# A change to a kernel

A Trainium2 kernel in raw Bass. Each change is traced through the code before it is run; then its result is given, and at the end why.

## The inputs

From the reference program:

~~~python
D_MODEL = 1024
BATCH = 1
SEQ = 2048
DEPTH = 1
HEAD_DIM = 64
ATTN_GROUPS = ((128, 1), (512, 4), (2048, 16))
N_ATTN_GROUPS = len(ATTN_GROUPS)
HEADS_PER_GROUP = 8
N_ATTN_HEADS = N_ATTN_GROUPS * HEADS_PER_GROUP
ATTN_OUT_WIDTH = HEADS_PER_GROUP * HEAD_DIM
QKV_WIDTH = 3 * N_ATTN_HEADS * HEAD_DIM
BLOCK = 128
REL_BUCKETS = 32
REL_MAX_DIST = 2048
SSM_WIDTH = D_MODEL // 2
SSM_GROUP = 16
SSM_GROUPS = SSM_WIDTH // SSM_GROUP
SSM_STATE = 64
IN_WIDTH = QKV_WIDTH + SSM_WIDTH + 2 * D_MODEL
N_EXPERTS = 32
TOP_K = 4
D_FF = D_MODEL
SWIGLU_LIMIT = 7.0
SWIGLU_ALPHA = 1.702
EPS = 1e-6
kernel_name = "hybrid_dilated_attn_s5_moe_block"
~~~

The reference program's inputs, by name, type and shape:

~~~text
x: float32 [1, 2048, 1024]
g_mix: float32 [1, 1024]
w_in: float32 [1, 1024, 7168]
q_gain: float32 [1, 3, 64]
k_gain: float32 [1, 3, 64]
rel_bias: float32 [32, 24]
ssm_a_re: float32 [1, 32, 64]
ssm_a_im: float32 [1, 32, 64]
ssm_log_dt: float32 [1, 32]
ssm_b_re: float32 [1, 32, 64, 16]
ssm_b_im: float32 [1, 32, 64, 16]
ssm_c_re: float32 [1, 32, 16, 64]
ssm_c_im: float32 [1, 32, 16, 64]
ssm_d: float32 [1, 512]
w_glu: float32 [1, 512, 512]
b_glu: float32 [1, 512]
w_attn_proj: float32 [1, 512, 1024]
w_ssm_proj: float32 [1, 512, 1024]
w_out: float32 [1, 1024, 1024]
g_ffn: float32 [1, 1024]
w_router: float32 [1, 1024, 32]
b_router: float32 [1, 32]
w_gate_up: float32 [1, 32, 1024, 2048]
b_gate_up: float32 [1, 32, 2048]
w_down: float32 [1, 32, 1024, 1024]
b_down: float32 [1, 32, 1024]
~~~

## The kernel

This version passes the check below. Parts that the changes do not touch are left out, as marked.

~~~python
from contextlib import ExitStack
import numpy as np
import concourse.bass as bass
from concourse import mybir
ALU = mybir.AluOpType
ACT = mybir.ActivationFunctionType
AX = mybir.AxisListType
F32 = mybir.dt.float32
F32R = mybir.dt.float32r
I32 = mybir.dt.int32
U32 = mybir.dt.uint32
ds = bass.ds
P = 128
D = 1024
KD = D // P
S = 2048
NT = S // P
DH = 64
GROUPS = ((128, 1), (512, 4), (2048, 16))
HG = 8
AW = HG * DH
# ... lines 22 to 24 left out
CH = 512
NCH = S // CH
NBLK = CH // P
# ... lines 28 to 33 left out
PAIRS = SG // 2
# ... lines 35 to 40 left out
LARGE, MIDDLE, SMALL = 384, 320, 256
# ... lines 42 to 47 left out
class Tools:
# ... lines 49 to 56 left out
    def sem(self, name):
        self.taken.append(self.nc.alloc_semaphore(f"{self.tag}_{name}"))
        return self.taken[-1]
    def give_back(self):
        for sem in self.cleared:
            self.nc.release_semaphore(sem)
        Tools.used = Tools.used + self.taken
    def clear_used(self, pool):
        for sem in Tools.used:
            pool.sem_clear(sem)
        self.cleared, Tools.used = Tools.used, []
    def sems(self, names):
        return [self.sem(n) for n in names.split()]
class Steps:
    def __init__(self, eng, sem, base=0):
        self.eng, self.sem, self.base, self.n = eng, sem, base, 0
    def __call__(self, ins):
        self.n += 1
        ins.then_inc(self.sem, 1)
        self.eng.wait_ge(self.sem, self.base + self.n)
def stop_until(eng, sem, value, tick):
    eng.wait_ge(sem, value)
# ... lines 79 to 83 left out
        t_ = Tools(nc, ctx, "cst")
# ... lines 85 to 97 left out
def project(nc, x, g_row, w_in, ident, ssm, rel_bias, onehot, prm, rho, s5_d, rows_d, rep_d, u_d, qkv_d, gate_d,
            pads, fills):
    XR, RAW, RING, OR, OB = 3, 4, 9, 3, 6
# ... lines 101 to 107 left out
    BP = 4
# ... lines 109 to 120 left out
    with ExitStack() as ctx:
        t_ = Tools(nc, ctx, "prj")
        hh, hl = (t_.sb(n, [P, KD, S], F32R) for n in ("hh", "hl"))
        raw = [t_.sb(f"raw{r}", [P, AW]) for r in range(RAW)]
        wh, wl = (t_.sb(n, [P, RING, AW], F32R) for n in ("wh", "wl"))
        xt = [t_.sb(f"x{r}", [P, D]) for r in range(XR)]
        gb = t_.sb("gb", [P, D])
        sq = t_.sb("sq", [P, AW])
        ot = [t_.sb(f"o{r}", [P, AW]) for r in range(OR)]
# ... lines 130 to 133 left out
        hss, hms, hrms, hrstd = (t_.sb(n, [P, 2, HG]) for n in ("hss", "hms", "hrms", "hrstd"))
        pt = [t_.ps(f"t{h}") for h in range(2)]
# ... lines 136 to 141 stand in the diff
            "g_in ss_ready ms_ready rms_ready rstd_ready h_ready turned hh_ready hl_ready wh_ready wl_ready "
            "w_free mm o_ready summed sq_ready hss_ready hms_ready hrms_ready hrstd_ready")
        tab_out = [t_.sem(f"tab_out{z}") for z in range(2)]
# ... lines 145 to 148 left out
        cpad_out = [t_.sem(f"cpad_out{z}") for z in range(2)]
# ... lines 150 to 165 left out
        hot = [t[0:BUCKETS + 1, at:at + STEPS_W] for t, at in ((xt[0], 128), (xt[1], 0), (xt[1], 512))]
        rows = [t[0:HG, at:at + STEPS_W] for t, at in ((xt[2], 0), (xt[2], 512), (gb, 0))]
# ... lines 168 to 170 left out
        inm = [place(xt[2], 2 * W * z, 2, W) for z in range(2)]
        itmp = [place(gb, W * n, TS, SC) for n in range(2)]
# ... lines 173 to 178 stand in the diff
        def splits_at(m, t):
            if m + 1 == NM:
                return []
            first = (m + 1) * KD
            return [first] if t == 5 else list(range(first + 1, first + KD)) if t == NT - 1 else []
        with nc.Block() as block:
            @block.gpsimd
            def _(pool):
# ... lines 187 to 193 left out
                def output_map(p):
# ... lines 195 to 198 left out
                    flat = lambda t: t.rearrange("p j c -> p (j c)")
# ... lines 200 to 204 left out
                    pool.tensor_tensor(cpad[z][:, 1, :], flat(ctmp[0]), flat(ctmp[1]), ALU.add).then_inc(cpad_ready, 1)
                    pool.wait_ge(cpad_ready, p + 1)
                def input_map(p):
# ... lines 208 to 210 left out
                    flat = lambda t: t.rearrange("p j c -> p (j c)")
# ... lines 212 to 216 left out
                    pool.tensor_tensor(inm[z][:, 1, :], flat(itmp[0]), flat(itmp[1]), ALU.add).then_inc(inm_ready, 1)
# ... lines 218 to 224 left out
            def _(sp):
# ... lines 226 to 234 stand in the diff
                    sp.dma_start(xt[b % XR][:, :], x[b * P:(b + 1) * P, :]).then_inc(x_in[b % XR], 16)
                def store(n):
                    m, t = divmod(n, NT)
                    kind, _, where = mats[m]
                    sp.wait_ge(o_ready, n + 1)
                    if kind == GATE:
                        f, c = divmod(t, NCH)
                        dst = gate_d[:, where * (AW // P) + f, c * CH:(c + 1) * CH]
                    elif kind == U:
                        dst = u_d[t * P:(t + 1) * P, :]
                    else:
                        dst = qkv_d[where[0], t * P:(t + 1) * P, where[1], :]
                    sp.dma_start(dst, ot[n % OR][:, :]).then_inc(o_out[n % OR], 16)
# ... lines 248 to 272 left out
                def store_rows():
                    sp.wait_ge(rows_saved, NG)
# ... lines 275 to 285 stand in the diff
                    for t in range(NT):
# ... lines 287 to 289 left out
                        if n:
                            store(n - 1)
                        ahead = min(NS, (m + 1) * KD + RAW + (0 if t < 6 else 1))
# ... lines 293 to 329 left out
                for r in range(OR):
                    sp.wait_ge(o_out[r], 16 * len(range(r, NM * NT, OR)))
            @block.tensor
            def _(pe):
                def turn(b):
                    pe.wait_ge(h_ready, b + 1)
                    for h in range(2):
                        if b:
                            pe.wait_ge(hl_ready, 2 * (b - 1) + h + 1)
                        for k in range(4):
                            last = pe.transpose(pt[h][:, k * P:(k + 1) * P],
                                                xt[b % XR][:, (4 * h + k) * P:(4 * h + k + 1) * P], ident[:, :])
                        last.then_inc(turned, 1)
# ... lines 343 to 360 left out
                turn(0)
# ... lines 362 to 368 stand in the diff
                        if n >= OB:
# ... lines 370 to 375 stand in the diff
                                f, c = divmod(t, NCH)
                                cols, toks = slice(f * P, (f + 1) * P), slice(c * CH, (c + 1) * CH)
                                pairs = ((wh[:, s % RING, cols], hh[:, k, toks]), (wh[:, s % RING, cols], hl[:, k, toks]),
                                         (wl[:, s % RING, cols], hh[:, k, toks]))
                            else:
                                toks = slice(t * P, (t + 1) * P)
                                pairs = ((hh[:, k, toks], wh[:, s % RING, :]), (hh[:, k, toks], wl[:, s % RING, :]),
                                         (hl[:, k, toks], wh[:, s % RING, :]))
# ... lines 384 to 400 left out
            def _(act):
                act.dma_start(gb[:, :], on_rows(g_row, P)).then_inc(g_in, 16)
                def square(b):
                    act.wait_ge(x_in[b % XR], 16 * (b // XR) + 16)
                    if b >= 2:
                        act.wait_ge(ms_ready, b - 1)
                    for h in range(2):
                        if b or h:
                            act.wait_ge(ss_ready, 2 * b + h)
                        act.activation(sq[:, :], xt[b % XR][:, h * AW:(h + 1) * AW], ACT.Square,
                                       accum_out=ss[:, 2 * (b % 2) + h:2 * (b % 2) + h + 1]).then_inc(ss_ready, 1)
                def root(b):
                    act.wait_ge(ms_ready, b + 1)
                    act.activation(rms[:, b % 2:b % 2 + 1], ms[:, b % 2:b % 2 + 1], ACT.Sqrt).then_inc(rms_ready, 1)
                def high(b):
                    for h in range(2):
                        act.wait_ge(turned, 2 * b + h + 1)
# ... lines 418 to 431 stand in the diff
                    if kind == Q:
# ... lines 433 to 437 left out
                        act.activation(hrms[:, i % 2, :], hms[:, i % 2, :], ACT.Sqrt).then_inc(hrms_ready, 1)
# ... lines 439 to 457 stand in the diff
                        if n:
                            leave(n - 1)
                        for s in splits_at(m, t):
                            split(s)
# ... lines 462 to 467 left out
                leave(NM * NT - 1)
# ... lines 469 to 475 stand in the diff
                        dve.wait_ge(rms_ready, b - 1)
                    tt(ms[:, z], ss[:, 2 * (b % 2):2 * (b % 2) + 1], ss[:, 2 * (b % 2) + 1:2 * (b % 2) + 2],
# ... lines 478 to 483 stand in the diff
                    if b == 0:
                        dve.wait_ge(g_in, 16)
                    stt(xt[b % XR][:, :], xt[b % XR][:, :], rstd[:, z], gb[:, :], ALU.mult, ALU.mult).then_inc(h_ready, 1)
                def low(b):
                    for h in range(2):
                        part = (slice(None), slice(4 * h, 4 * h + 4), slice(b * P, (b + 1) * P))
                        dve.wait_ge(hh_ready, 2 * b + h + 1)
                        tt(hl[part], pt[h][:, :].rearrange("p (k n) -> p k n", k=4), hh[part].bitcast(F32),
# ... lines 492 to 498 stand in the diff
                        return
# ... lines 500 to 509 left out
                    if n >= OR:
                        dve.wait_ge(o_out[n % OR], 16 * (n // OR))
# ... lines 512 to 524 left out
                def square(re, im, a, b, t):
                    tt(t[0], a, a, ALU.mult)
                    tt(t[1], b, b, ALU.mult)
                    go(tt(t[2], a, b, ALU.mult))
                    tt(re, t[0], t[1], ALU.subtract)
                    go(tsc(im, t[2], 2.0, None, ALU.mult))
# ... lines 531 to 628 left out
                def save_pair(p):
# ... lines 630 to 639 left out
                    go_on(tt(skip, skip, dsk[:, p:p + 1].to_broadcast([2 * SC, SC]), ALU.mult))
                    tt(first_[:, 0:SC], first_[:, 0:SC], skip, ALU.add).then_inc(first_saved, 1)
# ... lines 642 to 655 stand in the diff
                            leave(n - 1)
                        if (m, t - 1) in pair_at:
                            save_pair(pair_at[m, t - 1])
                        for s in splits_at(m, t):
                            split(s)
# ... lines 661 to 672 left out
def s5(nc, u_d, ident, rho, s5_d, y_out):
    tab_d, cpad_d, inT_d, first_d = s5_d
    BP = 4
    NB = PAIRS // BP
# ... lines 677 to 679 left out
    with ExitStack() as ctx:
        t_ = Tools(nc, ctx, "s5")
# ... lines 682 to 698 left out
        tok_in = [t_.sem(f"tok_in{f}") for f in range(NB)]
        tab_in, map_in, cpad_in, f_in, y_stored = ([t_.sem(f"{n}{z}") for z in range(2)] for n in (
# ... lines 701 to 705 left out
        with nc.Block() as block:
            @block.sync
            def _(sp):
# ... lines 709 to 730 left out
                def store(b):
                    sp.wait_ge(o_saved, 4 * (b + 1))
                    sp.dma_start(y_out[:, b, :], yT[b % 2][:, :]).then_inc(y_stored[b % 2], 16)
# ... lines 734 to 739 left out
                load_outputs(1)
# ... lines 741 to 749 stand in the diff
            @block.gpsimd
# ... lines 751 to 837 left out
            def _(act):
                def save_inputs(p):
# ... lines 840 to 843 left out
                    act.activation(u8[b % 2][:, q, :, :, :].rearrange("p h k n -> p (h k) n"), ps_t[:, :, :],
                                   ACT.Copy).then_inc(u8_ready, 1)
                def save_states(b, n):
# ... lines 847 to 849 left out
                    act.activation(xs[:, 2 * n:2 * n + 2, :, :], ps_x[n][:, :, :, :], ACT.Copy).then_inc(x_saved, 1)
# ... lines 851 to 869 left out
            def _(dve):
                tt, stt = dve.tensor_tensor, dve.scalar_tensor_tensor
                go = Steps(dve, step_v)
                def scan(b):
# ... lines 874 to 889 left out
                    dve.tensor_tensor_scan(flat(z_out), flat(decay), flat(z_in), 0.0, ALU.mult, ALU.add).then_inc(scanned, 1)
# ... lines 891 to 905 left out
                def flat(t):
                    return t[:, :, :, :].rearrange("p r q n -> p (r q n)")
# ... lines 908 to 934 left out
def attention(nc, qkv_d, q_gain, k_gain, rep_d, ident, pieces, spare, att_d):
    NB, PR = 6, 3
# ... lines 937 to 943 left out
    with ExitStack() as ctx:
        t_ = Tools(nc, ctx, "att")
# ... lines 946 to 956 left out
        raw = [t_.sb(f"raw{r}", [P, 2 * AW]) for r in range(PR)]
# ... lines 958 to 961 left out
        blk_in = [t_.sem(f"blk_in{r}") for r in range(NB)]
        ao_out = [t_.sem(f"ao_out{z}") for z in range(AO)]
        raw_in = [t_.sem(f"raw_in{r}") for r in range(PR)]
        bias_in = [t_.sem(f"bias_in{g}") for g in range(len(GROUPS))]
        (gain_in, gain_ready, high, low, zeros, q_turned, q_ready, k_turned, k_ready, k_kept, s_mm, s_read, p_ready, t_mm, pt_ready, pv_mm,
         o_saved) = t_.sems("gain_in gain_ready high low zeros q_turned q_ready k_turned k_ready k_kept s_mm s_read p_ready t_mm "
# ... lines 968 to 973 left out
        with nc.Block() as block:
            @block.sync
            def _(sp):
# ... lines 977 to 979 left out
                def load(n):
                    g, row, step, _ = blocks[n]
                    if n >= NB:
                        sp.wait_ge(pv_mm, PB * (n - NB + 2))
                    sp.dma_start(blk[n % NB][:, :, :], qkv_d[g, row:row + (P - 1) * step + 1:step, :, :]).then_inc(
# ... lines 985 to 996 left out
                for n in range(NBL):
                    if n + NB - 1 < NBL:
                        load(n + NB - 1)
                    if n % 2 == 0 and n // 2 < len(pieces):
                        r = n // 2
                        if r >= PR:
                            sp.wait_ge(low, r - PR + 1)
                        sp.dma_start(raw[r % PR][:, :], pieces[r][0]).then_inc(raw_in[r % PR], 16)
# ... lines 1005 to 1011 left out
            def _(pool):
# ... lines 1013 to 1015 left out
                for n in range(NBL):
# ... lines 1017 to 1021 left out
                    if n % 2 and n // 2 < len(pieces):
                        r = n // 2
                        _, h, l = pieces[r]
                        pool.wait_ge(raw_in[r % PR], 16 * (r // PR) + 16)
                        pool.tensor_copy(h, raw[r % PR][:, :]).then_inc(high, 1)
                        pool.wait_ge(high, r + 1)
                        pool.tensor_tensor(l, raw[r % PR][:, :], h.bitcast(F32), ALU.subtract).then_inc(low, 1)
            @block.tensor
            def _(pe):
                def turn_q(n):
                    pe.wait_ge(blk_in[n % NB], 16 * (n // NB) + 16)
# ... lines 1033 to 1093 left out
            def _(act):
                act.wait_ge(zeros, 2)
                def save_q(n):
                    act.wait_ge(q_turned, n + 1)
                    for e in range(2):
                        rows = slice(DH * e, DH * e + DH)
                        act.activation(qz[n % 2][rows, e:HG:2, :], qk[rows, :, :], ACT.Copy).then_inc(q_ready, 1)
# ... lines 1101 to 1110 left out
                def save_o(n):
                    act.wait_ge(pv_mm, PB * (n + 1))
                    act.activation(ao[n % AO][:, :, 0:DH], ob[n % 2][:, :].rearrange("p (h d) -> p h d", h=HG),
                                   ACT.Copy).then_inc(o_saved, 1)
# ... lines 1115 to 1163 left out
                        save_p(step - 2)
def mix(nc, ident, yT_d, att_d, gate_d, weights, b_glu, w_out, spare, mixed_d):
# ... lines 1166 to 1172 stand in the diff
        ring = [t_.sb(f"ring{r}", [P, 2, CH]) for r in range(GR)]
        gh, gl, wsh, wsl, wah, wal = weights
        bg = t_.sb("bg", [P, KA])
        a_at, c_at, m_at = KA * CH, KA * CH + 2 * NG * HG * RW, KA * CH + 2 * NG * HG * RW + 2 * AW
        y = spare[:, 0:a_at].rearrange("p (k n) -> p k n", k=KA)
        yh, yl, ah, al = ([t_.sb(f"{n}{z}", [P, KA, CH], F32R) for z in range(2)] for n in ("yh", "yl", "ah", "al"))
# ... lines 1179 to 1183 left out
        low, den, rden = ([t_.sb(f"{n}{z}", [P, HG]) for z in range(2)] for n in ("low", "den", "rden"))
# ... lines 1185 to 1189 left out
        ring_in = [t_.sem(f"ring_in{r}") for r in range(GR)]
        a_in = [t_.sem(f"a_in{z}") for z in range(2)]
        mx_out = [t_.sem(f"mx_out{r}") for r in range(MR)]
        (bg_in, y_in, yh_ready, yl_ready, glu_mm, sig, gated, y2h_ready, y2l_ready, step, added,
# ... lines 1194 to 1201 stand in the diff
                def load_gates(t):
                    c, o = divmod(t, NO)
                    r = t % GR
                    if t >= GR:
                        sp.wait_ge(weighed_a, t - GR + 1)
                        sp.wait_ge(weighed_b, t - GR + 1)
# ... lines 1208 to 1214 stand in the diff
                        sp.wait_ge(combined, n - 1)
                    for g in range(NG):
                        sp.dma_start(a[n % 2][g][:, :, :].rearrange("p h w -> p (h w)"),
                                     att_d[g, n * P:(n + 1) * P, :]).then_inc(a_in[n % 2], 16)
                def store(t):
                    c, o = divmod(t, NO)
                    sp.wait_ge(mx_ready, t + 1)
                    sp.dma_start(mixed_d[:, o, c * CH:(c + 1) * CH], mx[t % MR][:, :]).then_inc(mx_out[t % MR], 16)
                load_y(0)
# ... lines 1224 to 1248 stand in the diff
                    sp.wait_ge(mx_out[r], 16 * len(range(r, NCH * NO, MR)))
            @block.tensor
            def _(pe):
                def turn(n):
                    pe.wait_ge(combined, n + 1)
                    if n >= 2:
                        pe.wait_ge(al_ready, n - 1)
# ... lines 1256 to 1268 stand in the diff
                        last.then_inc(glu_mm, 1)
                def product(c, o, j):
                    z, t = c % 2, c * NO + o
# ... lines 1272 to 1281 stand in the diff
                    last.then_inc(mm, 1)
                glu(0, range(KA // 2))
                turn(0)
                glu(0, range(KA // 2, KA))
                turn(1)
                product(0, 0, 0)
                product(0, 1, 0)
                turn(2)
                turn(3)
                for c in range(NCH):
                    more = c + 1 < NCH
# ... lines 1293 to 1318 stand in the diff
                        act.wait_ge(combined, n - 1)
                    act.activation(wgt[n % 2][:, :, :], dif[n % 2][:, :, :], ACT.Exp).then_inc(w_ready, 1)
                def save(n):
                    act.wait_ge(turned, n + 1)
                    act.activation(ah[n // NBLK % 2][:, :, n % NBLK * P:(n % NBLK + 1) * P], pt[n % 2][:, :, :],
                                   ACT.Copy).then_inc(ah_ready, 1)
                split_y(0)
# ... lines 1326 to 1331 left out
                sigmoid(0, 2)
                sigmoid(0, 3)
                split_gated(0)
                save(1)
                weigh(2)
                weigh(3)
                save(2)
# ... lines 1339 to 1368 stand in the diff
                    dve.wait_ge(a_in[z], 16 * NG * (n // 2) + 16 * NG)
                    m = [x[:, :, DH] for x in a[z]]
                    chain(tt(low[z][:, :], m[0], m[1], ALU.min))
                    chain(tt(low[z][:, :], low[z][:, :], m[2], ALU.min))
                    for g in range(NG):
                        last = tt(dif[z][:, g, :], low[z][:, :], m[g], ALU.subtract)
                    last.then_inc(dif_ready, 1)
                def combine(n):
# ... lines 1377 to 1397 left out
                def save(n):
                    part_ = (slice(None), slice(None), slice(n % NBLK * P, (n % NBLK + 1) * P))
                    z = n // NBLK % 2
                    dve.wait_ge(ah_ready, n + 1)
                    tt(al[z][part_], pt[n % 2][:, :, :], ah[z][part_].bitcast(F32), ALU.subtract).then_inc(al_ready, 1)
# ... lines 1403 to 1425 left out
                compare(2)
                compare(3)
                combine(2)
                combine(3)
                save(2)
                save(3)
                for c in range(NCH):
# ... lines 1433 to 1453 stand in the diff
                for t in range(NCH * NO):
# ... lines 1455 to 1457 left out
def route(nc, x, mixed_d, w, g_row, w_router, b_router, ident, upper, ones, acc_d, h2_d, slots_d,
          table_d):
    with ExitStack() as ctx:
        t_ = Tools(nc, ctx, "rt")
        wh, wl = (t_.sb(n, [P, KD, D], F32R) for n in ("wh", "wl"))
# ... lines 1463 to 1480 left out
        both, upto, before = (t_.sb(n, [P, 3 * NE]) for n in ("both", "upto", "before"))
# ... lines 1482 to 1488 left out
        x_in = [t_.sem(f"x_in{z}") for z in range(2)]
        x1_out = [t_.sem(f"x1_out{z}") for z in range(2)]
        h2_out = [t_.sem(f"h2_out{z}") for z in range(2)]
        tick = t_.sem("tick")
# ... lines 1493 to 1497 left out
        with nc.Block() as block:
# ... lines 1499 to 1515 left out
            def _(act):
# ... lines 1517 to 1520 left out
                def normalise(t, z):
                    act.wait_ge(ms_ready, t + 1)
                    act.activation(rms[:, :], ms[:, :], ACT.Sqrt).then_inc(rms_ready, 1)
                    act.dma_start(rows(acc_d, t), x1[z][:, :]).then_inc(x1_out[z], 16)
                    act.wait_ge(h2_ready, t + 3)
                    act.dma_start(rows(h2_d, t), h2[z][:, :]).then_inc(h2_out[z], 16)
                def save(t):
                    for h in range(2):
                        act.wait_ge(turned, 2 * t + h + 3)
                        if h == 0:
                            act.wait_ge(lg_mm, t + 1)
                        act.activation(h2T[:, 4 * h:4 * h + 4, :], pt[h][:, :].rearrange("p (k n) -> p k n", k=4),
                                       ACT.Copy).then_inc(h2T_ready, 1)
# ... lines 1534 to 1537 left out
                def split(t, i, z, first=False):
                    if not first:
                        act.wait_ge(mm, 2 * t - 2)
                    act.wait_ge(x_in[z], 32 * i + 32)
                    act.activation(mh[z][:, :], mt[z][:, :], ACT.Copy).then_inc(mh_ready, 1)
# ... lines 1543 to 1549 left out
                for k in range(KD):
                    act.activation(wh[:, k, :], w[:, k, :], ACT.Copy).then_inc(wh_ready, 1)
# ... lines 1552 to 1570 left out
            def _(pe):
                pe.sem_inc(lg_mm, 1)
                pe.sem_inc(turned, 2)
                def project(t, z, h, first=False):
# ... lines 1575 to 1577 left out
                    for k in range(KD):
                        if first:
                            pe.wait_ge(wl_ready, k + 1)
# ... lines 1581 to 1584 left out
                def turn(t, z):
                    pe.wait_ge(h2_ready, t + 3)
                    for h in range(2):
                        if h == 0:
                            pe.wait_ge(h2T_ready, 2 * t + 2)
                        for k in range(4):
                            last = pe.transpose(pt[h][:, k * P:(k + 1) * P],
                                                h2[z][:, (4 * h + k) * P:(4 * h + k + 1) * P], ident[:, :])
                        last.then_inc(turned, 1)
# ... lines 1594 to 1644 left out
            def _(dve):
# ... lines 1646 to 1651 left out
                def normalise(t, z, i, chain):
                    dve.wait_ge(x1_out[z], 16 * i + 16)
                    dve.wait_ge(h2_out[z], 16 * i + 16)
                    dve.wait_ge(x_in[z], 32 * i + 32)
                    for h in range(2):
                        dve.wait_ge(mm, 2 * t + h + 1)
                        tt(x1[z][:, h * 512:(h + 1) * 512], po[z][h][:, :], xt[z][:, h * 512:(h + 1) * 512],
                           ALU.add).then_inc(x1_ready, 1)
                    dve.wait_ge(x1_ready, 2 * t + 6)
                    chain(dve.tensor_tensor_reduce(junk[:, :], x1[z][:, :], x1[z][:, :], 1.0, 0.0, ALU.mult, ALU.add,
                                                   ss[:, :]))
                    tsc(ms[:, :], ss[:, :], 1.0 / D, EPS, ALU.mult, ALU.add).then_inc(ms_ready, 1)
                    dve.wait_ge(rms_ready, t + 1)
                    chain(dve.reciprocal(rstd[:, :], rms[:, :]))
                    dve.wait_ge(turned, 2 * t + 2)
                    stt(h2[z][:, :], x1[z][:, :], rstd[:, :], gb[:, :], ALU.mult, ALU.mult).then_inc(h2_ready, 1)
                def split(t, z):
                    dve.wait_ge(mh_ready, t + 1)
                    tt(ml[z][:, :], mt[z][:, :], mh[z][:, :].bitcast(F32), ALU.subtract).then_inc(ml_ready, 1)
# ... lines 1671 to 1705 left out
                for k in range(KD):
                    dve.wait_ge(wh_ready, k + 1)
                    tt(wl[:, k, :], w[:, k, :], wh[:, k, :], ALU.subtract).then_inc(wl_ready, 1)
# ... lines 1709 to 1764 left out
def experts(nc, ident, w_gu, b_gu, w_down, b_down, h2_d, acc_d, slots_d, table_d):
    RAW = 4
    G3 = LARGE // P
    B6 = 2 * G3
    with ExitStack() as ctx:
        t_ = Tools(nc, ctx, "ex")
# ... lines 1771 to 1780 left out
        t1, sg, t2, t4, at = ([t_.sb(f"{n}{z}", [P, LARGE]) for z in range(2)] for n in ("t1", "sg", "t2", "t4", "at"))
# ... lines 1782 to 1785 left out
        wg_in = [t_.sem(f"wg_in{r}") for r in range(RAW)]
        wd_in = [t_.sem(f"wd_in{r}") for r in range(RAW)]
# ... lines 1788 to 1793 left out
        tick = t_.sem("tick")
# ... lines 1795 to 1799 left out
        def flat(w):
            return w if len(w.shape) == 2 else w.rearrange("p k j n -> p (k j n)")
        def counts_for(b, nb):
            return 1 if b < nb - 1 else 1 + B6 - nb
        with nc.Block() as block:
            @block.sync
            def _(sp):
# ... lines 1807 to 1827 left out
                with sp.Fori(0, n) as i:
# ... lines 1829 to 1838 left out
                    for f in range(RAW):
                        sp.wait_ge(wgl_ready, NF * i + NF - RAW + f + 1)
                        sp.wait_ge(wdl_ready, NF * i + NF - RAW + f + 1)
                        weights(e, f)
                for r in range(RAW):
                    sp.wait_ge(wg_in[r], n * (16 * NF // RAW) + 16)
                    sp.wait_ge(wd_in[r], n * (16 * NF // RAW) + 16)
# ... lines 1846 to 1890 left out
            def _(pe):
                pe.sem_inc(down_mm, 1)
                n0, n1, n = numbers(pe)
                def turn(i, b, nb):
                    g, h = divmod(b, 2)
                    if b >= 2:
                        pe.wait_ge(xl_ready, B6 * i + b - 1)
                    for k in range(4):
                        last = pe.transpose(gu[b % 2][:, k * P:(k + 1) * P],
                                            xg[:, g, (4 * h + k) * P:(4 * h + k + 1) * P], ident[:, :])
                    last.then_inc(turned, counts_for(b, nb))
# ... lines 1902 to 1951 left out
            def _(act):
                n0, n1, n = numbers(act)
                def split_gate_up(i, f, free=None):
                    if free is not None:
                        act.wait_ge(gu_mm, free)
                    act.wait_ge(wg_in[f % RAW], 16 * (NF // RAW) * i + 16 * (f // RAW) + 16)
                    act.activation(flat(wgh[f % 2][:, :, :, :]), flat(wg[f % RAW][:, :, :, :]), ACT.Copy).then_inc(
                        wgh_ready, 1)
                def split_down(i, f, free=None):
                    if free is not None:
                        act.wait_ge(down_mm, free)
                    act.wait_ge(wd_in[f % RAW], 16 * (NF // RAW) * i + 16 * (f // RAW) + 16)
                    act.activation(wdh[f % 2][:, :], wd[f % RAW][:, :], ACT.Copy).then_inc(wdh_ready, 1)
                def save_x(i, nb):
                    for b in range(nb):
                        g, h = divmod(b, 2)
                        act.wait_ge(turned, B6 * i + b + 1)
                        act.activation(xh[:, 4 * h:4 * h + 4, g * P:(g + 1) * P],
                                       gu[b % 2][:, :].rearrange("p (k n) -> p k n", k=4),
                                       ACT.Copy).then_inc(xh_ready, counts_for(b, nb))
# ... lines 1972 to 1992 left out
            def _(dve):
# ... lines 1994 to 1996 left out
                def split_gate_up(s, z, r):
                    dve.wait_ge(wgh_ready, s + 1)
                    tt(flat(wgl[z][:, :, :, :]), flat(wg[r][:, :, :, :]), flat(wgh[z][:, :, :, :]).bitcast(F32),
                       ALU.subtract).then_inc(wgl_ready, 1)
                def split_down(s, z, r):
                    dve.wait_ge(wdh_ready, s + 1)
                    tt(wdl[z][:, :], wd[r][:, :], wdh[z][:, :].bitcast(F32), ALU.subtract).then_inc(wdl_ready, 1)
                def save_x(i, nb):
                    for b in range(nb):
# ... lines 2006 to 2008 left out
                        tt(xl[part], gu[b % 2][:, :].rearrange("p (k n) -> p k n", k=4), xh[part].bitcast(F32),
                           ALU.subtract).then_inc(xl_ready, counts_for(b, nb))
                def tile(i, size):
# ... lines 2012 to 2018 left out
                    for f in range(NF):
# ... lines 2020 to 2034 left out
                        tt(atl[z][:, w], at[z][:, w], ath[z][:, w].bitcast(F32), ALU.subtract).then_inc(act_ready, 1)
# ... lines 2036 to 2058 left out
def hybrid_layer(nc, a, acc_d):
# ... lines 2060 to 2074 left out
    with ExitStack() as outer:
# ... lines 2076 to 2088 left out
        with ExitStack() as over:
            spare = Tools(nc, over, "wo").sb("spare", [P, KD * D])
            with ExitStack() as ctx:
                KA = AW // P
# ... lines 2093 to 2147 left out
~~~

## The check

Each version is built for the chip and then run in the instruction-level simulator with its race detector on. The run must end, and the outputs must be finite and agree with the reference within bounds. A version can fail by a data race, a semaphore race, a deadlock, NaN or inf, wrong values, a read of memory that it has not written, or a refusal by the build. The simulator fills memory that was never written with NaN and refuses most reads of bytes that still belong to an earlier tile.

## Change 1, to the kernel above

~~~diff
--- before.py
+++ after.py
@@ -136,6 +136,7 @@
         po = [t_.ps(f"p{n}") for n in range(OB)]
         x_in = [t_.sem(f"x_in{r}") for r in range(XR)]
         raw_in = [t_.sem(f"raw_in{r}") for r in range(RAW)]
+        first_in = [t_.sem(f"first_in{r}") for r in range(OR)]
         o_out = [t_.sem(f"o_out{r}") for r in range(OR)]
         (g_in, ss_ready, ms_ready, rms_ready, rstd_ready, h_ready, turned, hh_ready, hl_ready, wh_ready, wl_ready,
          w_free, mm, o_ready, summed, sq_ready, hss_ready, hms_ready, hrms_ready, hrstd_ready) = t_.sems(
@@ -173,6 +174,11 @@
         inT = place(gb, 2 * W, 2 * KT, P)
         first_ = sq[0:2 * SC, 0:W]
         skip = sq[0:2 * SC, W:W + SC]
+        def landed(s):
+            r = s % RAW
+            if RAW <= s < RAW + OR:
+                return ot[s - RAW], first_in[s - RAW], 16
+            return raw[r], raw_in[r], 16 * (s // RAW + 1 - (s >= RAW and r < OR))
         pair_at = {((CONST + p // 4), CONST_AT[p % 4]): p for p in range(PAIRS)}
         kinds = [k for k, _, _ in mats for _ in range(NT)]
         before = [sum(k == Q for k in kinds[:n]) for n in range(len(kinds) + 1)]
@@ -226,9 +232,10 @@
                 def load_slice(s):
                     m, k = divmod(s, KD)
                     col = mats[m][1]
-                    if s >= RAW:
+                    if s >= RAW + OR:
                         sp.wait_ge(wl_ready, s - RAW + 1)
-                    sp.dma_start(raw[s % RAW][:, :], w_in[k * P:(k + 1) * P, col:col + AW]).then_inc(raw_in[s % RAW], 16)
+                    buf, sem, _ = landed(s)
+                    sp.dma_start(buf[:, :], w_in[k * P:(k + 1) * P, col:col + AW]).then_inc(sem, 16)
                 def load_x(b):
                     if b >= XR:
                         sp.wait_ge(turned, 2 * (b - XR) + 2)
@@ -275,11 +282,13 @@
                     for g in range(NG):
                         sp.dma_start(rows_d[g * HG:(g + 1) * HG, :], rows[g]).then_inc(rows_out, 16)
                 load_x(0)
+                load_slice(0)
+                load_slice(1)
                 load_x(1)
-                for s in range(RAW):
+                for s in range(2, RAW + OR):
                     load_slice(s)
                 load_x(2)
-                for s in range(RAW, KD):
+                for s in range(RAW + OR, KD):
                     load_slice(s)
                 loaded = KD
                 for m in range(NM):
@@ -362,7 +371,7 @@
                 for m, (kind, _, _) in enumerate(mats):
                     for t in range(NT):
                         n = m * NT + t
-                        if m == 0 and t + 1 < NT:
+                        if m == 0 and 0 < t < NT - 1:
                             turn(t + 1)
                         if m == 0:
                             pe.wait_ge(hl_ready, 2 * t + 2)
@@ -370,6 +379,8 @@
                             pe.wait_ge(o_ready, n - OB + 1)
                         for k in range(KD):
                             s = m * KD + k
+                            if n == 0 and k == KD // 2:
+                                turn(1)
                             if t == 0:
                                 pe.wait_ge(wl_ready, s + 1)
                             if kind == GATE:
@@ -418,14 +429,15 @@
                         act.activation(hh[:, 4 * h:4 * h + 4, b * P:(b + 1) * P],
                                        pt[h][:, :].rearrange("p (k n) -> p k n", k=4), ACT.Copy).then_inc(hh_ready, 1)
                 def split(s):
-                    act.wait_ge(raw_in[s % RAW], 16 * (s // RAW) + 16)
+                    buf, sem, value = landed(s)
+                    act.wait_ge(sem, value)
                     if s >= RING:
                         m, k = divmod(s - RING, KD)
                         if k == KD - 1:
                             act.wait_ge(mm, m * NT + NT)
                         else:
                             act.wait_ge(w_free, m * (KD - 1) + k + 1)
-                    act.activation(wh[:, s % RING, :], raw[s % RAW][:, :], ACT.Copy).then_inc(wh_ready, 1)
+                    act.activation(wh[:, s % RING, :], buf[:, :], ACT.Copy).then_inc(wh_ready, 1)
                 def leave(n):
                     kind = kinds[n]
                     act.wait_ge(mm, n + 1)
@@ -439,19 +451,26 @@
                     else:
                         if n >= OR:
                             act.wait_ge(o_out[n % OR], 16 * (n // OR))
+                        else:
+                            act.wait_ge(wl_ready, RAW + n + 1)
                         if kinds[n - 1] == Q:
                             act.wait_ge(o_ready, n)
                         act.activation(ot[n % OR][:, :], po[n % OB][:, :],
                                        ACT.Sigmoid if kind == GATE else ACT.Copy).then_inc(o_ready, 1)
                 square(0)
                 root(0)
-                for s in range(KD):
+                split(0)
+                split(1)
+                square(1)
+                high(0)
+                root(1)
+                for s in range(2, KD):
                     split(s)
-                high(0)
+                high(1)
                 for m in range(NM):
                     for t in range(NT):
                         n = m * NT + t
-                        if m == 0 and t + 1 < NT:
+                        if m == 0 and 0 < t < NT - 1:
                             square(t + 1)
                             root(t + 1)
                             high(t + 1)
@@ -469,7 +488,7 @@
             @block.vector
             def _(dve):
                 tt, tsc, stt = dve.tensor_tensor, dve.tensor_scalar, dve.scalar_tensor_tensor
-                def normalise(b):
+                def mean(b):
                     z = slice(b % 2, b % 2 + 1)
                     dve.wait_ge(ss_ready, 2 * b + 2)
                     if b >= 2:
@@ -478,6 +497,8 @@
                        ALU.add).then_inc(summed, 1)
                     dve.wait_ge(summed, b + 1)
                     tsc(ms[:, z], ms[:, z], 1.0 / D, EPS, ALU.mult, ALU.add).then_inc(ms_ready, 1)
+                def normalise(b):
+                    z = slice(b % 2, b % 2 + 1)
                     dve.wait_ge(rms_ready, b + 1)
                     dve.reciprocal(rstd[:, z], rms[:, z]).then_inc(rstd_ready, 1)
                     dve.wait_ge(rstd_ready, b + 1)
@@ -492,7 +513,7 @@
                            ALU.subtract).then_inc(hl_ready, 1)
                 def split(s):
                     dve.wait_ge(wh_ready, s + 1)
-                    tt(wl[:, s % RING, :], raw[s % RAW][:, :], wh[:, s % RING, :].bitcast(F32), ALU.subtract).then_inc(
+                    tt(wl[:, s % RING, :], landed(s)[0][:, :], wh[:, s % RING, :].bitcast(F32), ALU.subtract).then_inc(
                         wl_ready, 1)
                 def leave(n):
                     if kinds[n] != Q:
@@ -642,14 +663,22 @@
                     dve.wait_ge(first_saved, p + 1)
                     if p + 2 < PAIRS:
                         blocks(p + 2)
+                mean(0)
                 normalise(0)
-                for s in range(KD):
+                split(0)
+                split(1)
+                mean(1)
+                low(0)
+                split(2)
+                normalise(1)
+                for s in range(3, KD):
                     split(s)
-                low(0)
+                low(1)
                 for m in range(NM):
                     for t in range(NT):
                         n = m * NT + t
-                        if m == 0 and t + 1 < NT:
+                        if m == 0 and 0 < t < NT - 1:
+                            mean(t + 1)
                             normalise(t + 1)
                             low(t + 1)
                         if n:
@@ -741,9 +770,9 @@
                 load_tok(3)
                 for b in range(2, NB):
                     load_maps(b)
+                for b in range(2, NB):
                     load_outputs(b)
-                    store(b - 2)
-                for b in range(NB - 2, NB):
+                for b in range(NB):
                     store(b)
                 for z in range(2):
                     sp.wait_ge(y_stored[z], 16 * NB // 2)
@@ -1166,7 +1195,9 @@
     KA = AW // P
     NO = D // P
     NG = len(GROUPS)
-    COMBINE_AT, TURN_AT, GLU_AT = (0, 2, 3), (1, 3, 4, 6), 4
+    COMBINE_AT, TURN_AT, SPLIT_AT = ((2, 3, 4, 5), (0, 1, 3, 4)), ((3, 4, 5, 6), (1, 3, 4, 5)), (1, 0)
+    GLU_AT = {2: (0, 1), 4: (2, 3)}
+    GATED_AT, LOAD_AT = (3, 5), ((3, 4, 5, 6), (1, 2, 4, 5))
     GR, MR, OB = 3, 3, 4
     with ExitStack() as ctx:
         t_ = Tools(nc, ctx, "mix")
@@ -1194,8 +1225,6 @@
          dif_ready, w_ready, combined, turned, ah_ready, al_ready, mm, weighed_a, weighed_b, mx_ready, wo_in) = t_.sems(
             "bg_in y_in yh_ready yl_ready glu_mm sig gated y2h_ready y2l_ready step added "
             "dif_ready w_ready combined turned ah_ready al_ready mm weighed_a weighed_b mx_ready wo_in")
-        def flat(t):
-            return t[:, :, :].rearrange("p k n -> p (k n)")
         with nc.Block() as block:
             @block.sync
             def _(sp):
@@ -1208,7 +1237,7 @@
                     sp.dma_start(ring[r][:, :, :], gate_d[:, o:2 * NO:NO, c * CH:(c + 1) * CH]).then_inc(ring_in[r], 16)
                 def load_y(c):
                     if c:
-                        sp.wait_ge(y2l_ready, c)
+                        sp.wait_ge(y2l_ready, KA * c)
                     sp.dma_start(y[:, :, :], yT_d[:, :, c * CH:(c + 1) * CH]).then_inc(y_in, 16)
                 def load_att(n):
                     if n >= 2:
@@ -1224,25 +1253,29 @@
                 load_att(0)
                 load_att(1)
                 sp.dma_start(bg[:, :], b_glu).then_inc(bg_in, 16)
-                for n in range(2, NBLK + 2):
-                    load_att(n)
                 for t in range(GR):
                     load_gates(t)
+                load_att(2)
+                load_att(3)
+                load_y(1)
+                load_att(4)
+                load_att(5)
                 for c in range(NCH):
                     for o in range(NO):
                         t = c * NO + o
-                        if o == 0 and c + 1 < NCH:
-                            load_y(c + 1)
+                        if o == 6 and c + 2 < NCH:
+                            load_y(c + 2)
                         if t + GR < NCH * NO:
                             load_gates(t + GR)
                         if c == NCH - 1 and o < 4:
                             if o == 0:
-                                sp.wait_ge(y2l_ready, NCH)
+                                sp.wait_ge(y2l_ready, KA * NCH)
                                 sp.wait_ge(turned, NT)
                             sp.dma_start(spare[:, 2 * o * D:2 * (o + 1) * D],
                                          w_out[:, 2 * o:2 * (o + 1), :].rearrange("p k n -> p (k n)")).then_inc(wo_in, 16)
-                        if c + 1 < NCH and o in TURN_AT and NBLK * (c + 1) + TURN_AT.index(o) + 2 < NT:
-                            load_att(NBLK * (c + 1) + TURN_AT.index(o) + 2)
+                        at = LOAD_AT[c > 0]
+                        if c + 1 < NCH and o in at and NBLK * (c + 1) + at.index(o) + 2 < NT:
+                            load_att(NBLK * (c + 1) + at.index(o) + 2)
                         store(t)
                 sp.wait_ge(wo_in, 64)
                 for r in range(MR):
@@ -1256,13 +1289,14 @@
                     for f in range(NFT):
                         last = pe.transpose(pt[n % 2][:, f, :], comb[n % 2][:, f * P:(f + 1) * P], ident[:, :])
                     last.then_inc(turned, 1)
-                def glu(c, parts=range(KA)):
+                def glu(c, parts):
                     z = c % 2
-                    pe.wait_ge(yl_ready, c + 1)
                     for f in parts:
                         if KA * c + f >= 2:
                             pe.wait_ge(sig, KA * c + f - 1)
                         for k in range(KA):
+                            if f == 0:
+                                pe.wait_ge(yl_ready, KA * c + k + 1)
                             for w, x in ((gh, yh), (gh, yl), (gl, yh)):
                                 last = pe.matmul(pg[f % 2][:, :], w[:, k, f * P:(f + 1) * P], x[z][:, k, :],
                                                  start=(k == 0 and w is gh and x is yh), stop=(k == KA - 1 and w is gl))
@@ -1272,10 +1306,12 @@
                     b = (2 * t + j) % OB
                     if t >= 2:
                         pe.wait_ge((weighed_b, weighed_a)[j], t - 1)
-                    if o == 0:
-                        pe.wait_ge(*((y2l_ready, c + 1), (al_ready, NBLK * c + NBLK))[j])
+                    if o == 0 and j == 1:
+                        pe.wait_ge(al_ready, NBLK * c + NBLK)
                     wh, wl, xh, xl = ((wsh, wsl, yh, yl), (wah, wal, ah, al))[j]
                     for k in range(KA):
+                        if o == 0 and j == 0:
+                            pe.wait_ge(y2l_ready, KA * c + k + 1)
                         for w, x in ((wh, xh), (wh, xl), (wl, xh)):
                             last = pe.matmul(po[b][:, :], w[:, k, o * P:(o + 1) * P], x[z][:, k, :],
                                              start=(k == 0 and w is wh and x is xh), stop=(k == KA - 1 and w is wl))
@@ -1293,26 +1329,29 @@
                     for o in range(NO):
                         if c or o >= 2:
                             product(c, o, 0)
-                        if more and o in TURN_AT:
-                            turn(NBLK * (c + 1) + TURN_AT.index(o))
+                        if more and o in TURN_AT[c > 0]:
+                            turn(NBLK * (c + 1) + TURN_AT[c > 0].index(o))
                         product(c, o, 1)
-                        if more and o == GLU_AT:
-                            glu(c + 1)
+                        if more and o in GLU_AT:
+                            glu(c + 1, GLU_AT[o])
             @block.scalar
             def _(act):
                 def split_y(c):
                     act.wait_ge(y_in, 16 * c + 16)
                     if c >= 2:
                         act.wait_ge(mm, 2 * NO * (c - 1))
-                    act.activation(flat(yh[c % 2]), flat(y), ACT.Copy).then_inc(yh_ready, 1)
+                    for k in range(KA):
+                        act.activation(yh[c % 2][:, k, :], y[:, k, :], ACT.Copy).then_inc(yh_ready, 1)
                 def sigmoid(c, f):
                     act.wait_ge(glu_mm, KA * c + f + 1)
                     if KA * c + f >= 2:
                         act.wait_ge(gated, KA * c + f - 1)
                     act.activation(sg[f % 2][:, :], pg[f % 2][:, :], ACT.Sigmoid, bias=bg[:, f:f + 1]).then_inc(sig, 1)
                 def split_gated(c):
-                    act.wait_ge(gated, KA * c + KA)
-                    act.activation(flat(yh[c % 2]), flat(y), ACT.Copy).then_inc(y2h_ready, 1)
+                    act.wait_ge(glu_mm, KA * c + KA)
+                    for k in range(KA):
+                        act.wait_ge(gated, KA * c + k + 1)
+                        act.activation(yh[c % 2][:, k, :], y[:, k, :], ACT.Copy).then_inc(y2h_ready, 1)
                 def weigh(n):
                     act.wait_ge(dif_ready, n + 1)
                     if n >= 2:
@@ -1339,30 +1378,49 @@
                 save(3)
                 for c in range(NCH - 1):
                     n = NBLK * (c + 1)
-                    weigh(n)
-                    split_y(c + 1)
-                    save(n)
-                    weigh(n + 1)
-                    weigh(n + 2)
-                    save(n + 1)
-                    save(n + 2)
-                    weigh(n + 3)
-                    for f in range(KA):
-                        sigmoid(c + 1, f)
+                    if c == 0:
+                        split_y(c + 1)
+                        weigh(n)
+                        weigh(n + 1)
+                        sigmoid(c + 1, 0)
+                        sigmoid(c + 1, 1)
+                        save(n)
+                        weigh(n + 2)
+                        save(n + 1)
+                        weigh(n + 3)
+                        sigmoid(c + 1, 2)
+                        sigmoid(c + 1, 3)
+                        save(n + 2)
+                    else:
+                        weigh(n)
+                        split_y(c + 1)
+                        save(n)
+                        weigh(n + 1)
+                        weigh(n + 2)
+                        sigmoid(c + 1, 0)
+                        sigmoid(c + 1, 1)
+                        save(n + 1)
+                        weigh(n + 3)
+                        save(n + 2)
+                        sigmoid(c + 1, 2)
+                        sigmoid(c + 1, 3)
                     split_gated(c + 1)
                     save(n + 3)
             @block.vector
             def _(dve):
                 tt = dve.tensor_tensor
                 def split_y(c):
-                    dve.wait_ge(yh_ready, c + 1)
-                    tt(flat(yl[c % 2]), flat(y), flat(yh[c % 2]).bitcast(F32), ALU.subtract).then_inc(yl_ready, 1)
+                    for k in range(KA):
+                        dve.wait_ge(yh_ready, KA * c + k + 1)
+                        tt(yl[c % 2][:, k, :], y[:, k, :], yh[c % 2][:, k, :].bitcast(F32), ALU.subtract).then_inc(yl_ready, 1)
                 def gate(c, f):
                     dve.wait_ge(sig, KA * c + f + 1)
                     tt(y[:, f, :], y[:, f, :], sg[f % 2][:, :], ALU.mult).then_inc(gated, 1)
                 def split_gated(c):
-                    dve.wait_ge(y2h_ready, c + 1)
-                    tt(flat(yl[c % 2]), flat(y), flat(yh[c % 2]).bitcast(F32), ALU.subtract).then_inc(y2l_ready, 1)
+                    for k in range(KA):
+                        dve.wait_ge(y2h_ready, KA * c + k + 1)
+                        tt(yl[c % 2][:, k, :], y[:, k, :], yh[c % 2][:, k, :].bitcast(F32), ALU.subtract).then_inc(
+                            y2l_ready, 1)
                 chain = Steps(dve, step)
                 def compare(n):
                     z = n % 2
@@ -1433,21 +1491,25 @@
                     more = c + 1 < NCH
                     for o in range(NO):
                         n = NBLK * (c + 1)
-                        if more and o == 1:
+                        at = COMBINE_AT[c > 0]
+                        if more and o in at:
+                            if at.index(o) == 0 or at[at.index(o) - 1] != GATED_AT[0]:
+                                compare(n + at.index(o))
+                            combine(n + at.index(o))
+                        if more and o == SPLIT_AT[c > 0]:
                             split_y(c + 1)
-                        if more and o in COMBINE_AT:
-                            compare(n + COMBINE_AT.index(o))
-                            combine(n + COMBINE_AT.index(o))
-                        if more and o == GLU_AT + 1:
-                            compare(n + 3)
-                            combine(n + 3)
-                            for f in range(KA):
-                                gate(c + 1, f)
+                        if more and o == GATED_AT[0]:
+                            compare(n + at.index(o) + 1)
+                            gate(c + 1, 0)
+                            gate(c + 1, 1)
+                        if more and o == GATED_AT[1]:
+                            gate(c + 1, 2)
+                            gate(c + 1, 3)
                         weighed(c * NO + o)
-                        if more and o == GLU_AT + 1:
+                        if more and o == GATED_AT[1]:
                             split_gated(c + 1)
-                        if more and o in TURN_AT:
-                            save(n + TURN_AT.index(o))
+                        if more and o in TURN_AT[c > 0]:
+                            save(n + TURN_AT[c > 0].index(o))
             @block.gpsimd
             def _(pool):
                 t_.clear_used(pool)
~~~

### Trace

1. Hunks in order.
- `project`: three semaphores `first_in`; `landed(s)` sends slices 4, 5, 6 to `ot[0..2]`.
- SP loads slices 0 and 1 before `x(1)`, and `load_slice` waits only from s = 7.
- PE: `turn(1)` moves to k = 4 of n = 0. ACT: `split` uses `landed`, `leave` gains a `wl_ready` wait, and `square(1)`/`high(1)` move up.
- DVE: `mean` is separated from `normalise`, and the order is new.
- `s5` SP: all `load_outputs` precede the stores.
- `mix`: new position tables; `yh_ready`, `yl_ready`, `y2h_ready`, `y2l_ready` count KA per chunk; `load_y`, `load_att`, `load_gates` are reordered; `glu` is cut in two; the ACT and DVE schedules are new.

2. Do the `landed` values match the increments? RAW = 4, OR = 3. Slices 0 to 3 give 16 on each `raw_in`. s = 7: r = 3, 16*(1+1-0) = 32, the second load of `raw[3]`. s = 8: r = 0, 16*(2+1-1) = 32, also the second. s = 11: r = 3, 48, the third. Slices 4 to 6 wait for 16 on their own semaphores. The values agree.

3. Is a raw slot overwritten early? s = 7 waits `wl_ready` ≥ 4, so split(3) has finished with `raw[3]`; s = 8 waits for 5. For `ot[n]`, the ACT `leave` now has `act.wait_ge(wl_ready, RAW + n + 1)`: n = 0 waits for 5, so slice 4 has been read by both engines. If the kind is Q, DVE writes `ot[n]` after its own split(7), having waited `wh_ready` for ACT's read. The VectorE queue is strict FIFO, as the Trainium skill states in its PSUM page, so its read starts first. For ACT's write of `ot[n]`, behind that wait, the hazard is covered.

4. Does the start of `project` run dry? ACT: square(0), root(0), split 0, split 1, square(1), high(0), root(1), split 2 to 7, high(1). DVE: mean(0), normalise(0), split 0, split 1, mean(1), low(0), split 2, normalise(1), split 3 to 7, low(1). PE: turn(0), then products k = 0..3, which need `wl_ready` ≥ 4. high(0) needs turn(0), which needs normalise(0). root(1) needs mean(1), which DVE reaches after `wh_ready` 2. normalise(1) needs root(1), issued before ACT's split 2. turn(1) needs `h_ready` 2 and `hl_ready` 2, both earlier on DVE. SP's slice 7 needs `wl_ready` 4. No cycle exists there. turn(1) inside the group of `po[0]` writes the banks of `pt`, so that group's bits stay.

5. Are all blocks turned? turn(0), turn(1), then t = 1..14 gives 2..15. `mean(2)` follows normalise(1), so `rms` slot 0 has been read before root(2) can rewrite it. The last is 15, and ACT and DVE use the same condition.

6. `s5`: the waits of `load_maps` and `load_outputs` are left out. store(0) now follows load_outputs(3); whether that load needs a result beyond batch 1 cannot be read from the printed lines.

7. `mix`, the y chain. KA = 4, NO = 8, NCH = 4. `load_y(1)` waits `y2l_ready` ≥ 4, chunk 0 complete; load_y(2) waits for 8. PE glu(1, (0, 1)) waits `yl_ready` 5..8 at k = 0..3. `split_gated` in ACT overwrites `yh` only after `glu_mm` ≥ 4c+4, so every glu read of it is over. DVE's overwrite of `yl` follows `y2h_ready`. These accesses are ordered.

8. DVE, chunk c = 0, n = 4, `at` = (2,3,4,5). o = 1: split_y(1). o = 2: compare(4), combine(4), weighed(2). o = 3: `at[0]` is 2, not 3, so compare(5), combine(5); then `if more and o == GATED_AT[0]` runs compare(4+1+1 = 6), gate(1,0), gate(1,1); only after that does weighed(3) come. o = 4 skips the compare and combines 6. Each block from 4 to 7 is compared once.

9. Is block 6 loaded by the time compare(6) asks for it? The wait is `dve.wait_ge(a_in[z], 16 * NG * (n // 2) + 16 * NG)`: z = 0, 48*3 + 48 = 192. `a_in[0]` receives 48 from each of load_att(0), (2), (4), (6). 192 therefore requires load_att(6). The prelude issues only 0 to 5.

10. Where does SP issue load_att(6)? `LOAD_AT[0]` = (3,4,5,6) and the index is NBLK*(c+1)+at.index(o)+2 = 4+0+2 = 6 at o = 3. In that same trip, `load_gates(t + GR)` stands earlier: t = 3 gives load_gates(6), which waits `weighed_a` ≥ 6-3+1 = 4 and `weighed_b` ≥ 4.

11. Which call supplies the fourth increment? The body of `weighed` is left out, so its count is inferred from printed users. load_gates(3) reuses slot 0 and waits for 1, after weighed(0); PE's product at t = 2 reuses the banks of t = 0 and waits for t-1 = 1. Both mean one increment per t, so 4 means weighed(3). ACT's printed loop has no such work, and the Trainium skill's PSUM page says GpSimd cannot read PSUM, so reading `po` falls to DVE's `weighed(c * NO + o)`.

12. The cycle: DVE stands in compare(6), before weighed(3), until load_att(6) lands. SP stands in load_gates(6), before load_att(6), until weighed(3). Could another queue break it? Only `load_att` increments `a_in`, and only SP calls it. Before the change, `TURN_AT` = (1,3,4,6) put load_att(6) at o = 1, two trips before compare(6).

13. Later chunks: `LOAD_AT[1]` = (1,2,4,5) issues n+2 at o = 1 and n+3 at o = 2. DVE compares both at o = 3, after weighed at o = 2, so SP gets past its gates. combine(n+1) at o = 1 frees the slot for n+3. These would run; the stall belongs to c = 0 alone. Both load_y(2) at o = 6 and the last `wo` wait, `y2l_ready` ≥ 16, depend on earlier DVE trips only.

14. Weighing. The slice loads into `ot` and the early turn hold up on the printed waits. The `s5` reordering is partly unseen. The SP/DVE cycle in `mix` at t = 3 does not depend on timing, since both queues issue in program order, and no race found in the printed lines precedes it. The forecast is that the run stops there, with DVE on `a_in[0]` ≥ 192 and SP on `weighed_a` ≥ 4.

Verdict before the run: it deadlocks (chance of passing: 4 in 100).

### Result

The version deadlocked.

~~~text
DeadlockException: Deadlock detected!
simulate(): machine quiescent with 36 timeline(s) still parked — deadlock:
  core 0 I-17899: parked on SemWait { wait: SyncWait { sync_type: semaphore, id: 252, ant_name: Some("mix_weighed_a"), wait_mode: sem_ge_imm, wait_value: Some(4), wait_reg: None }, receive_overhead_ns: 0 }
  core 0 I-18366: parked on SemWait { wait: SyncWait { sync_type: semaphore, id: 253, ant_name: Some("mix_weighed_b"), wait_mode: sem_ge_imm, wait_value: Some(4), wait_reg: None }, receive_overhead_ns: 29 }
  core 0 I-19319: parked on SemWait { wait: SyncWait { sync_type: semaphore, id: 245, ant_name: Some("mix_dif_ready"), wait_mode: sem_ge_imm, wait_value: Some(7), wait_reg: None }, receive_overhead_ns: 4 }
  core 0 I-19670: parked on SemWait { wait: SyncWait { sync_type: semaphore, id: 229, ant_name: Some("mix_a_in0"), wait_mode: sem_ge_imm, wait_value: Some(192), wait_reg: None }, receive_overhead_ns: 7 }
  core 0 I-19672: parke
~~~

## Trying a fix

Steps 9 to 12 found it. `mix_a_in0` at 192 is DVE's compare(6), `mix_weighed_a` at 4 SP's load_gates(6), `mix_weighed_b` at 4 PE's product t = 5, `mix_dif_ready` at 7 ACT's weigh(6). The 3 heading `LOAD_AT[0]` must be 2. The message is cut.

~~~diff
--- before.py
+++ after.py
@@ -1198,5 +1198,5 @@
     COMBINE_AT, TURN_AT, SPLIT_AT = ((2, 3, 4, 5), (0, 1, 3, 4)), ((3, 4, 5, 6), (1, 3, 4, 5)), (1, 0)
     GLU_AT = {2: (0, 1), 4: (2, 3)}
-    GATED_AT, LOAD_AT = (3, 5), ((3, 4, 5, 6), (1, 2, 4, 5))
+    GATED_AT, LOAD_AT = (3, 5), ((2, 4, 5, 6), (1, 2, 4, 5))
     GR, MR, OB = 3, 3, 4
     with ExitStack() as ctx:
~~~

At o = 2, SP waits for weighed(2) and, for slot 0, `combined` ≥ 5; DVE reaches both before compare(6). Blocks 7, 8 and 9 keep trips 4, 5 and 6, where combine(5), (6) and (7) come early enough. The index still yields each block once and adds no semaphore or space. Later chunks close on the printed waits. The remaining risk is a race or wait in the left-out bodies of `combine` and `weighed`. Chance of passing: 88 in 100.

The patched version passed the check.

The run bears out the cause: with load_att(6) issued in trip o = 2, the whole program ends and its outputs agree; it was not run on a chip. The patch cures the fault and undoes only the late position of that one load. In trip o = 2, store(2) now stands behind the load's wait for `combined` ≥ 5. The words "must be 2" were too strong: on the printed waits a 1 would break this cycle too, since combine(4) stands ahead of compare(6), but that was not run. The printed tables show no second place to mend, and no run tested the `s5` or `project` hunks alone.

## Why change 1 failed

Queues that issue in program order cannot pass a wait, so a load must not stand behind a wait that its consumer can release only after it has received that load's data. The rule comes from the code. A chip would hang too, because the debugging page of the Trainium skill names unsatisfiable semaphore waits as a cause of hangs. Before the change, load_att(6) stood two trips ahead of compare(6), so its data needed nothing from weighed(3).

The trace in hindsight. Steps 9 to 12 decided it, and recounted they hold, the older order with load_att(6) at o = 1 and compare(6) at o = 3 included. Step 11 inferred from users that the left-out `weighed` gives one increment per t; the parked waits agree with it. Step 6 left the `s5` reordering open. The failing run settles no outputs, but the patched version keeps the `s5` and `project` changes, so the check finds no fault in them. Step 13's claim for later chunks holds by the printed order: `LOAD_AT[1]` and the place of its loads behind `load_gates` are unchanged in the patched version, which ran to the end with them, though no run tests them alone.

To carry over. When a schedule table moves a load, or a consumer's wait that stands ahead of the work that frees a ring slot, find the trip in which the load queue issues that data. Then check every wait standing before it in that queue against what the consumer has finished by then.
